# A change to a kernel

A Trainium2 kernel in raw Bass. Each change is traced through the code before it is run; then its result is given, and at the end why.

## The inputs

From the reference program:

~~~python
D_MODEL = 1024
BATCH = 1
SEQ = 1024
DEPTH = 2
DEC_BATCH = 8
DEC_SEQ = 4
PAST_LEN = 2048
PAGE_SIZE = 128
N_EVEN = (DEPTH + 1) // 2
N_ODD = DEPTH // 2
W_CONV = D_MODEL // 2
CONV_WIDTH = 31
N_HEADS = 8
HEAD_DIM = 64
KV_HEADS = 2
GROUP = N_HEADS // KV_HEADS
W_ATTN = N_HEADS * HEAD_DIM
KV_W = 2 * KV_HEADS * HEAD_DIM
CMP_STRIDE = 16
CMP_BLOCK = 2 * CMP_STRIDE
SEL_BLOCK = 64
N_SEL = 16
WINDOW = 512
Q_BLOCK = 128
W_POOL = D_MODEL
POOL_WINDOWS = (2, 4, 8, 16)
N_POOL_GROUPS = 4
POOL_GROUP_W = W_POOL // N_POOL_GROUPS
POOL_MAX = 16
LN_EPS = 1e-5
NEG_INF = -1e30
SEL_FORCE = 1e9
DEEPNORM_ALPHA = (2 * DEPTH) ** 0.25
DEEPNORM_BETA = (8 * DEPTH) ** -0.25
EVEN_SPLITS = (W_CONV, W_CONV, W_CONV, W_ATTN, KV_W, KV_W, KV_W, 3 * N_HEADS, W_ATTN)
E_IN = 3 * W_CONV + 2 * W_ATTN + 3 * KV_W + 3 * N_HEADS
kernel_name = 'hybrid_conv_nsa_pool_decoder_step'
~~~

The reference program's inputs, by name, type and shape:

~~~text
x_prompt: float32 [1, 1024, 1024]
x_sample: float32 [8, 4, 1024]
cache_kv_cmp: float32 [1, 160, 128, 2, 2, 64]
cache_kv_sel: float32 [1, 160, 128, 2, 2, 64]
state_win_kv: float32 [1, 8, 512, 2, 2, 64]
state_conv: float32 [1, 8, 30, 512]
state_pool: float32 [1, 8, 15, 1024]
page_table: int32 [8, 16]
w_in_even: float32 [1, 1024, 3352]
w_cmp: float32 [1, 32, 2, 2, 64]
conv_w: float32 [1, 31, 512]
conv_b: float32 [1, 512]
conv_ln_g: float32 [1, 512]
conv_ln_b: float32 [1, 512]
w_out_even: float32 [1, 1024, 1024]
w_in_odd: float32 [1, 1024, 2048]
w_pool_grp: float32 [1, 4, 256, 256]
pool_scale: float32 [1, 1024]
w_out_odd: float32 [1, 1024, 1024]
ln_g: float32 [2, 1024]
ln_b: float32 [2, 1024]
~~~

## The kernel

This version passes the check below. Parts that the changes do not touch are left out, as marked.

~~~python
from contextlib import ExitStack
import numpy as np
import concourse.bass as bass
from concourse import mybir
F32 = mybir.dt.float32
F32R = mybir.dt.float32r
BF16 = mybir.dt.bfloat16
I32 = mybir.dt.int32
ALU = mybir.AluOpType
ACT = mybir.ActivationFunctionType
AX = mybir.AxisListType.X
P = 128
D = 1024
SEQ = 1024
DB, DS = 8, 4
NSAMP = DB * DS
T = SEQ + NSAMP
CH = T // 3
KT = D // P
# ... lines 20 to 22 left out
HD = 64
GROUP = 4
# ... lines 25 to 43 left out
VW = PMAX - 1 + SEQ
VS = PMAX - 1 + DS
NM = 26
M_KV, M_Q, M_AG, M_G, M_BG = 8, 14, 18, 22, 23
NPAIR = 32
PAIRS = (0, 5, 5, 5, 5, 3, 3, 3, 3)
# ... lines 50 to 58 left out
def program(nc, x_prompt, x_sample, cache_kv_cmp, cache_kv_sel, state_win_kv, state_conv, state_pool, page_table,
# ... lines 60 to 63 left out
    with ctx:
# ... lines 65 to 67 left out
        def at(name, shape, dt, off):
            return nc.alloc_sbuf_tensor_at(name, shape, dt, offset=base + off)
# ... lines 70 to 74 left out
        PS = ctx.enter_context(nc.psum_tensor("PS", [P, 8, 512], F32))
# ... lines 76 to 78 left out
        Q = at("Q", [P, 4, T], F32, 67584)
# ... lines 80 to 104 left out
        ident = const("ident", [P, P])
# ... lines 106 to 128 left out
        X_IN = 16
# ... lines 130 to 133 left out
        (s_wh, s_wl, s_mm, s_ev, s_u, s_cv, s_conv) = sems(
# ... lines 135 to 162 left out
        VALUES, LAST_BANK = 5, 4
        def values_copied(eng):
            eng.wait_ge(s_tmv, VALUES)
# ... lines 166 to 202 left out
        def sp_program(sp):
# ... lines 204 to 206 left out
            for m in range(2, NM + 1):
# ... lines 208 to 226 left out
                if m == 25:
                    sp.wait_ge(s_ue, 2)
                    sp.dma_start(o_conv_p[0, 0], UROW[0:CW - 1, 0, :]).then_inc(s_urow, 16)
                    for b in range(DB):
                        sp.dma_start(o_conv_s[0, b, CW - 1 - DS:CW - 1], UROW[DS * b:DS * b + DS, 1, :]).then_inc(s_urow, 16)
            sp.wait_ge(s_gtok, 1)
            for t in range(DS):
                sp.dma_start(gate_dram[:, :, t, :], GTOK[t:NSAMP:DS, 8, :].rearrange("p (g c) -> p g c", c=3)).then_inc(s_gd, 16)
            sp.wait_ge(s_gd, 16 * DS)
# ... lines 236 to 242 left out
            for b in range(DB):
                sp.dma_start(o_win_s[0, b, WIN - DS:WIN].rearrange("t x g d -> t (x g d)"),
                             TM[DS * b:DS * b + DS, 8, 512:768]).then_inc(s_winst, 16)
# ... lines 246 to 254 left out
        def low(eng, m):
            n = width(m)
            eng.wait_ge(s_wh, m + 1)
            eng.tensor_tensor(WL[:, m % 2, :, 0:n], WRAW[:, m % 2, :, 0:n], WH[:, m % 2, :, 0:n].bitcast(F32),
                              ALU.subtract).then_inc(s_wl, 1)
        def pool_program(po):
            k = [0]
            def link(ins):
                k[0] += 1
                ins.then_inc(s_pool, 1)
                po.wait_ge(s_pool, k[0])
# ... lines 266 to 275 left out
            def gather(n):
                if n >= 2:
                    po.wait_ge(s_cpt, 8 * (n - 1))
                for b in range(4):
                    o = 8 + 8 * (n % 4) + 4 * (n // 4) + b
                    po.indirect_dma_start(out=XC[:, n % 2, b, :], out_offset=None, in_=cmp_quarters,
                                          in_offset=bass.IndirectOffsetOnAxis(ap=idx[:, o:o + 1], axis=0))\
                        .then_inc(s_xc[n % 2], 16)
# ... lines 284 to 287 left out
            def glu(i):
                po.wait_ge(s_ev, 2 + 2 * i + 2)
                po.tensor_tensor(U[:, i, CW - 1:UW], U[:, i, CW - 1:UW], SIG[:, 0:SEQ], ALU.mult)
                us = samples(U[:, i, UW:])[:, :, CW - 1:US]
                link(po.tensor_tensor(us, us, SIG[:, SEQ:T].rearrange("p (b t) -> p b t", b=DB), ALU.mult))
                po.tensor_copy(ULAST[:, i, 0:CW - 1], U[:, i, SEQ:UW])
                po.tensor_copy(ULAST[:, i, CW - 1:].rearrange("p (b t) -> p b t", b=DB), us).then_inc(s_u, 1)
            for m in range(1, LOW_DVE[0]):
# ... lines 296 to 298 left out
                if m < 8:
                    gather(m)
            po.wait_ge(s_vrow, X_IN + 48)
# ... lines 302 to 307 stand in the diff
            po.wait_ge(s_mean, 3)
            for kks in ((4, 6), (6, 8), (0, 4)):
                po.wait_ge(s_wh, NM + (2 if kks == (0, 4) else 1))
                high = WH[:, 0, 0:KT:2, :] if kks == (0, 4) else WHX[:, 2 * kks[0] - 8:2 * kks[1] - 8:2, :]
                ins = po.tensor_tensor(last_low(kks), WRAW[:, 0, kks[0]:kks[1], :], high.bitcast(F32), ALU.subtract)
# ... lines 313 to 319 stand in the diff
            for i in range(2):
                gated(i)
            pool_attention(po, link, gated)
            pool_late(po, link)
        def act_program(act):
            load_w(act, 0)
            act.dma_start(ROWS[0:CW, :], conv_w[0]).then_inc(s_rows, 16)
            for r, v in enumerate((conv_b, conv_ln_g, conv_ln_b)):
# ... lines 328 to 352 left out
            def evac(m):
                b0 = LAST_BANK if m == NM else 3 * (m % 2)
                three = PS[:, b0:b0 + 3, 0:CH]
                act.wait_ge(s_mm, m + 1)
                if m < M_KV and m % 2 == 0:
# ... lines 358 to 361 left out
                    act.activation(samples(U[:, i, UW:])[:, :, CW - 1:US],
                                   PS[:, b0 + 2, SEQ - 2 * CH:CH].rearrange("p (b t) -> p b t", b=DB),
                                   ACT.Copy).then_inc(s_ev, 1)
# ... lines 365 to 384 left out
                elif m == M_G:
                    act.wait_ge(s_rowst, X_IN + 32)
# ... lines 387 to 390 left out
                act.activation(out.rearrange("p (a c) -> p a c", a=3), three, f).then_inc(s_ev, 1)
            def square(n):
# ... lines 393 to 396 left out
                elif n >= NSQ:
                    act.wait_ge(s_sqs, X_IN + squared(n - NSQ))
# ... lines 399 to 416 left out
            for m in range(NM):
# ... lines 418 to 438 left out
                elif m == 23:
                    act.wait_ge(s_gt, 1)
                    act.activation(GTOK[:, 0:8, :], PS[:, 7, 0:192].rearrange("p (t g) -> p t g", g=24), ACT.Copy)
                    act.activation(GTOK[0:NSAMP, 8, :], PS[0:NSAMP, 7, 192:216], ACT.Copy).then_inc(s_gtok, 1)
# ... lines 443 to 456 left out
        def dve_program(v):
            k = [0]
            def link(ins):
                k[0] += 1
                ins.then_inc(s_dve, 1)
                v.wait_ge(s_dve, k[0])
            v.sem_inc(s_ev, 2)
# ... lines 464 to 514 left out
            def compress_prompt():
                v.wait_ge(s_ev, 2 + M_KV + 2)
# ... lines 517 to 526 left out
            def conv_samples():
# ... lines 528 to 543 left out
                v.sem_inc(s_cs, 1)
            TAPS = [(pair, t, i) for pair in range(2) for t in range(1, CW) for i in (2 * pair, 2 * pair + 1)]
            done = [0]
            def taps(n):
                for c in range(done[0], min(done[0] + n, len(TAPS))):
                    pair, t, i = TAPS[c]
# ... lines 550 to 556 left out
                    if done[0] % (2 * (CW - 1)) == 0:
                        v.wait_ge(s_cv, done[0])
                        v.sem_inc(s_conv, 2)
# ... lines 560 to 580 left out
            v.wait_ge(s_half, X_IN + 1)
# ... lines 582 to 589 left out
            def sum_squares(c):
                sq = [SQ[:, (4 * c + i) % NSQ, :] for i in range(4)]
                v.wait_ge(s_sq, 4 * c + 4)
                v.tensor_tensor(sq[1], sq[1], sq[0], ALU.add).then_inc(s_sqs, 1)
# ... lines 594 to 599 stand in the diff
            centre(2)
            sum_squares(1)
            sum_squares(2)
            for c in range(3):
                cols = slice(c * CH, c * CH + CH)
                v.wait_ge(s_stdc, c + 1)
# ... lines 606 to 617 stand in the diff
            def turn_small():
                pe.wait_ge(s_rows, 16 * 6)
                for i in range(4):
                    pe.transpose(PS[:, 7, 34 * i:34 * i + 34], ROWS[:, i * P:i * P + P], ident[0:34, 0:34])
                for x in range(2):
                    pe.transpose(PS[:, 7, 136 + 32 * x:168 + 32 * x], WCR[:, x * P:x * P + P], ident[0:32, 0:32])
                pe.transpose(PS[:, 7, 200:208], PSR[:, :], ident[0:8, 0:8]).then_inc(s_small, 1)
# ... lines 625 to 676 left out
            for a in range(2):
                if a == 0:
                    pe.wait_ge(s_xl, 16)
                for i in range(4):
                    ins = pe.transpose(PS[:, 6 + a, 120 * i:120 * i + 120], STC[:, a, i * P:i * P + P], ident[0:120, 0:120])
                ins.then_inc(s_small, 1)
            first(2, range(KT)).then_inc(s_mm, 1)
# ... lines 684 to 689 stand in the diff
                pe.wait_ge(s_sqs, X_IN + 3 * c + 3)
                if c == 2:
                    pe.wait_ge(s_stdc, 1)
                pe.matmul(PS[:, LN_BANK[1][c], 0:CH], meanm[:, :], SQ[:, (4 * c + 3) % NSQ, :], start=True, stop=True)\
                    .then_inc(s_sqr, 1)
            def one(m, between=()):
                pe.wait_ge(s_wl, m + 1)
                pe.wait_ge(s_ev, m + 1)
                pairs = PAIRS[m] if m < len(PAIRS) else 0
                halves = [(h * 3 * KT // (2 * pairs), sum(PAIRS[:m]) + h // 2, h % 2) for h in range(2 * pairs)]
# ... lines 700 to 724 left out
            pe.wait_ge(s_ev, 2 + M_Q)
# ... lines 726 to 737 left out
            for i in range(4):
                pe.transpose(PS[0:CW - 1, 6, i * P:i * P + P], ULAST[:, i, 0:CW - 1], ident[:, :])
                ins = pe.transpose(PS[0:NSAMP, 7, i * P:i * P + P], ULAST[:, i, CW - 1:], ident[:, :])
# ... lines 741 to 744 left out
            pe.transpose(PS[0:NCP, 6, 0:P], KCT[:, 1, 0:NCP], ident[:, :]).then_inc(s_vct, 1)
            one(M_G)
            one(23)
            pe.wait_ge(s_ev, 2 + M_G + 1)
            for tt in range(NTT):
                n = ntok(tt)
# ... lines 751 to 758 stand in the diff
            def last_block(kk, n):
                high = last_high((0, 4))[:, kk, :] if kk < 4 else last_high((4, 8))[:, kk - 4, :]
                low = last_low((0, 4))[:, kk, :] if kk < 4 else last_low((kk // 2 * 2, 0))[:, kk % 2, :]
# ... lines 762 to 766 left out
            pe.wait_ge(s_ev, 2 + NM - 1)
            for n in range(VALUES):
                if n == 4:
                    pe.wait_ge(s_stdc, 3)
                    for j, x in enumerate((3, 4, 5)):
                        ins = pe.transpose(PS[0:NSAMP, 7, j * P:j * P + P], KV[:, x, SEQ:T], ident[:, :])
                else:
                    if n == 3:
                        pe.wait_ge(s_ev, 2 + NM)
# ... lines 776 to 779 left out
                ins.then_inc(s_tmt, 1)
            pe.wait_ge(s_wl, NM + 1)
            pe.wait_ge(s_ev, 2 + NM)
# ... lines 783 to 788 left out
        (s_sc, s_nm, s_exp, s_rc, s_scl, s_tpt, s_pted, s_ptea, s_pv, s_om, s_oh, s_ol) = sems(
# ... lines 790 to 798 left out
        UNITS = [(qt, gp, br) for qt in (3, 2, 1, 0, 4, 5, 6, 7) for gp in range(2) for br in (SELBR, WINB, CMPB)]
        NP = 2 * len(UNITS)
        NO = 2 * (SEQ // P)
        QBD = at("QBD", [P, DB, 32], F32, 122496)
# ... lines 803 to 808 left out
        EMX, ENM, EDN, ERC = (SE[:, 27 + 4 * i:31 + 4 * i] for i in range(4))
        EDN2 = SE[:, 44:45]
        LOW = at("LOW", [P, 8], F32, 126624)
# ... lines 812 to 818 stand in the diff
        PTW = at("PTW", [P, 2, P], F32, 163584)
        M128, PC, PTC, OS = (TM[:, 2 * i:2 * i + 2, 512:640] for i in range(4))
        PTN = TM[0:NSAMP, 8, 256:768].rearrange("p (j r) -> p j r", j=2)[:, :, 0:P]
# ... lines 822 to 826 left out
        def window(b):
            return TM[:, 4 * (b % 2):4 * (b % 2) + 4, 0:256]
        (s_qbd, s_gr, s_cnm, s_cex, s_pcn, s_rank, s_snm, s_eex, s_ern, s_esc, s_pvb,
         s_xf, s_xe) = sems(
            "s_qbd", "s_gr", "s_cnm", "s_cex", "s_pcn", "s_rank", "s_snm", "s_eex",
            "s_ern", "s_esc", "s_pvb", "s_xf", "s_xe")
        s_wc = [s_wc0, s_wc1]
        s_ring = sems(*[f"s_ring{i}_{b}" for i in range(2) for b in range(4)])
        (s_pvq,) = sems("s_pvq")
        def key_tiles(u):
            qt, _, br = UNITS[u]
# ... lines 838 to 846 left out
        def mask_of(u):
            qt, _, br = UNITS[u]
# ... lines 849 to 856 left out
        for j in range(2 * NP):
            n = banks_each(j // 4)
            nxt = (nxt + n - 1) // n * n % NB
            row_waits.append(max(holder.get(nxt + i, -1) for i in range(n)))
# ... lines 861 to 871 left out
        PE_END, SOON, FREED, VALUES_READ, LANDS = 205, 140, 190, 315, 400
        BY_ROWS, WHOLE, BY_QUARTERS, BY_HALVES = "64 rows", "128 by 128", "32 columns", "64 columns"
        SWITCH, NEAR = 95, 150
        todo, about = {e: {} for e in ("PE", "DVE", "ACT", "POOL", "DMA")}, {}
        def step(engine, kind, what, ns, *after, mode=None):
            todo[engine].setdefault(kind, []).append(what)
            about[what] = (engine, kind, ns, [x for x in after if x], mode)
        def turn(kind, what, blocks, after, copied):
            step("PE", kind, what, 62 * blocks + 20, *after, mode=BY_ROWS)
            step("ACT", "P", ("ACT", what), 72 + 52 * blocks, (what, PE_END), *copied)
            step("DVE", "P", ("DVE", what), 65 + 67 * blocks, (what, PE_END), *copied)
        for p in range(NP):
            u, n = p // 2, nkeys(p // 2)
            step("PE", "S", ("S", p), max(70 + 1.67 * n, 220), *{(("M", w // 2, w % 2), SOON) for w in row_waits[2 * p:2 * p + 2] if w >= 0},
                 mode=BY_ROWS)
            for h in range(2):
# ... lines 888 to 894 stand in the diff
            fresh = TURNS[ts[0]][1] == 0 and TURNS[ts[0]][0] % 3 == 0
            step("PE", "V", ("V", k), 457 * len(ts), (("ACT", ("T", k)), 195), (("DVE", ("T", k)), 165),
                 (("O", u // 3 - 1), 215) if fresh and k else None, mode=BY_HALVES)
        for n in range(NO):
            step("DVE", "O", ("O", n), 335, (("V", last_turn[3 * n + 2]), VALUES_READ))
        for i in range(12):
            step("PE", "D", ("D", i), 482, mode=WHOLE)
        step("ACT", "B", ("gate",), 3600, (("D", 11), PE_END))
        for i in range(2, 4):
            step("POOL", "G", ("gated", i), 2430)
# ... lines 905 to 911 stand in the diff
            step("PE", "X", x, ns, bank7[0], *after, mode=mode)
            if x[0] != "pv" or x[2] == PV_PARTS - 1:
                BANK7.append(x)
        def take(engine, x, ns, *after):
            step(engine, "X", ("take", x), ns, (x, PE_END), *after)
            bank7[0] = (("take", x), SOON)
        def copied(x):
            return (("ACT", x), SOON), (("DVE", x), SOON)
        fill(("csc",), 640)
        step("DVE", "X", ("cmax",), 900, (("csc",), PE_END), (("D", 11), PE_END))
        step("ACT", "X", ("cexp",), 750, (("cmax",), 100))
        bank7[0] = (("cexp",), SOON)
        step("DVE", "X", ("cnorm",), 900, (("cexp",), 100))
        fill(("gs",), 440, (("cnorm",), SOON), mode=WHOLE)
        take("DVE", ("gs",), 1500)
        fill(("pct",), 330, (("take", ("gs",)), SOON), mode=WHOLE)
        take("ACT", ("pct",), 380)
        def gather(a, q, b, *after):
            step("POOL", "X", ("gather", a, q, b), 1250, *after)
            step("DMA", "L", ("land", a, q, b), 1700, (("gather", a, q, b), 1200))
        def windows(n, *after):
            step("DMA", "W", ("windows", n), 3400, *after)
        for b in range(4):
            gather(0, 0, b, (("gated", 3), 100))
        for b in range(4):
            gather(0, 1, b, (("H", 3), 100))
        for a in range(2):
# ... lines 939 to 963 stand in the diff
            fill(("new", a), 200)
            take("DVE", ("new", a), 500)
            step("DVE", "X", ("low", a), 330, (("take", ("new", a)), 0))
            for k in range(3):
                step("ACT", "X", ("sexp", a, k), 1162 if k < 2 else 920, (("low", a), 100))
            step("DVE", "X", ("srec", a), 420, (("sexp", a, 2), 150))
            for k in range(2):
                step("POOL", "X", ("sscale", a, k), 810 if k else 2080, (("srec", a), 100))
            for i in range(6):
                fill(("pt", a, i), 490 if i < 5 else 230, (("sscale", a, i // 4), 160), mode=WHOLE)
                take("ACT", ("pt", a, i), 600 if i < 5 else 370)
            for k in range(PV_PARTS):
                fill(("pv", a, k), (1705, 900, 900, 900, 915, 915)[k],
# ... lines 977 to 995 left out
        for x, (_, _, _, after, _) in about.items():
# ... lines 997 to 1006 left out
        for x in about:
            for y, _ in behind[x]:
                ahead[y].append(x)
        while ready:
            x = ready.pop()
            remains[x] = about[x][2] + max([0] + [lag + remains[y] for y, lag in behind[x]])
            for y in ahead[x]:
                missing[y] -= 1
# ... lines 1015 to 1022 stand in the diff
            first = None
            for e in todo:
                may = []
                for kind, line in todo[e].items():
                    for x in line[:1] if kind != "P" else [y for y in line if y[1] == turned_last[0]]:
                        _, _, ns, after, mode = about[x]
                        after = list(after)
                        if e == "PE" and kind in "TK" and turned_last[0]:
                            after += copied(turned_last[0])
                        if all(y in end for y, _ in after):
                            begin = max([now[e] + (SWITCH if mode != pe_mode and e == "PE" else 0)] + [end[y] + lag for y, lag in after])
                            may.append((begin, remains[x] + PREFER.get((e, kind), 0), kind, x))
# ... lines 1035 to 1037 left out
                begin, _, kind, x = max([m for m in may if m[0] <= soonest + NEAR], key=lambda m: m[1] - m[0])
                if first is None or soonest < first[0]:
                    first = (soonest, begin, e, kind, x)
            _, begin, e, kind, x = first
            now[e] = end[x] = begin + about[x][2]
            order[e].append(x)
            todo[e][kind].remove(x)
            if e == "PE":
# ... lines 1046 to 1052 stand in the diff
                return s_cex, 2
            return s_xe, filled[x] - (filled[x] > filled[("csc",)])
        def scores_of(p, h):
            u, b0 = p // 2, row_bank[2 * p + h]
            return flat(PS[:, b0:b0 + banks_each(u), :])[:, 0:nkeys(u)]
        def stat(p, h):
            return 2 * (p % 6) + h
        def rows_of(b):
            return slice(32 * (b % 4), 32 * (b % 4) + 32)
        def pair_rows(pair):
            return slice(64 * pair, 64 * pair + 64)
        def bank7_filled(x):
            return filled[x] - len([y for y in BANK7[:filled[x]] if y[0] == "pv"])
        def pe_attention(pe, last_block):
            def turn_free(x):
                if turn_no[x]:
                    pe.wait_ge(s_ptea, turn_no[x])
                    pe.wait_ge(s_pted, turn_no[x])
            def turn_halves(c, rows, x):
                for a in range(2):
                    half = slice(64 * a, 64 * a + 64)
                    ins = pe.transpose(PS[0:rows, 4 + a, c:c + 64], x[half, :], ident[half, half])
                return ins
            def values(k):
                x = ("T", k)
                pe.wait_ge(s_ptea, turn_no[x] + 1)
                pe.wait_ge(s_pted, turn_no[x] + 1)
                for j, t in enumerate(PAIRED[k]):
# ... lines 1081 to 1085 left out
                    kt = key_tiles(u)[i]
                    for h in range(2):
                        hb = HD * h
# ... lines 1089 to 1093 left out
            def bank7_free(x):
                if filled[x] > 1:
                    pe.wait_ge(*emptied(BANK7[filled[x] - 2]))
            def sample(x):
                if x[0] == "csc":
                    pe.wait_ge(s_qbd, 1)
                    pe.wait_ge(s_kcts, 1)
                    for b in range(DB):
                        ins = pe.matmul(PS[rows_of(b), 7, b // 4 * P:b // 4 * P + NCS], QBD[:, b, :], KCTS[:, b, 0:NCS],
                                        start=True, stop=True)
                    ins.then_inc(s_xf, 1)
                elif x[0] == "gs":
                    bank7_free(x)
# ... lines 1107 to 1110 left out
                    ins.then_inc(s_xf, 1)
                elif x[0] == "pct":
                    bank7_free(x)
                    pe.wait_ge(s_pcn, 4)
# ... lines 1115 to 1136 stand in the diff
                    for n, keys in enumerate((KV[:, 2, SEQ:T], KV[:, 4, SEQ:T])):
                        for b in range(4 * x[1], 4 * x[1] + 4):
                            ins = pe.matmul(PS[rows_of(b), 7, n * NSAMP:n * NSAMP + NSAMP], QBD[:, b, :], keys, start=True, stop=True)
                    ins.then_inc(s_xf, 1)
                elif x[0] == "pt":
                    _, a, i = x
                    bank7_free(x)
                    pe.wait_ge(s_esc, 2 * a + i // 4 + 1)
                    if i < 5:
                        for c in range(4):
                            p = SS[:, (4 * i + c) * P:(4 * i + c + 1) * P] if i < 4 else SW[:, c * P:c * P + P]
                            ins = pe.transpose(PS[:, 7, P * c:P * c + P], p, ident[:, :])
# ... lines 1149 to 1151 left out
                    ins.then_inc(s_xf, 1)
                elif x[0] == "pv":
                    _, a, part = x
                    if part == 0:
                        bank7_free(("pv", a, PV_PARTS - 1))
                    if part > 3:
                        for b in range(4):
                            pe.wait_ge(s_ring[4 * (part - 4) + b], 16 * (3 * a + 3))
                    if part == 3:
                        for i in range(2):
                            pe.wait_ge(s_wc[i], X_IN + 16 * (3 * a + 3))
                    four = range(4 * a, 4 * a + 4)
# ... lines 1164 to 1187 left out
                elif x[0] == "ot":
                    bank7_free(x)
                    pe.transpose(PS[:, 7, 0:P], OS[:, x[1], :], ident[:, :]).then_inc(s_xf, 1)
            values_copied(pe)
            for ev in order["PE"]:
                if ev == ("T", 0):
                    pe.wait_ge(s_ev, 2 + NM + 1)
                if ev[0] == "S":
# ... lines 1196 to 1200 left out
                    for b in range(0, nk, 512):
                        w = min(512, nk - b)
                        for h in range(2):
                            hb, j = HD * h, 2 * p + h
                            if b == 0 and row_waits[j] >= 0:
                                pe.wait_ge(s_nm, row_waits[j] + 1)
                            keys = {SELBR: KV[hb:hb + HD, 2, :], WINB: KV[hb:hb + HD, 4, :], CMPB: KCT[hb:hb + HD, 0, :]}[br]
                            ins = pe.matmul(PS[:, row_bank[j] + b // 512, 0:w], Q[hb:hb + HD, g, tok(qt)],
# ... lines 1209 to 1211 left out
                elif ev[0] == "T":
                    pe.wait_ge(s_scl, 4 * TURNS[PAIRED[ev[1]][-1]][0] + 4)
                    turn_free(ev)
                    for j, t in enumerate(PAIRED[ev[1]]):
                        u, i = TURNS[t]
                        cols = NCP if UNITS[u][2] == CMPB else P
                        for h in range(2):
# ... lines 1219 to 1224 stand in the diff
                    if ev[1] == 0:
                        pe.wait_ge(s_wl, NM + 2)
                    ins = last_block(ev[1] // 3, ev[1] % 3)
# ... lines 1228 to 1231 left out
                    pe_out_part(pe, 0, ev[1], range(FIRST_KK))
                else:
                    sample(ev)
# ... lines 1235 to 1240 stand in the diff
            rows, k = NCP if UNITS[u][2] == CMPB else P, len(PAIRED[x[1]])
            out = PT[x[1] % 2][0:rows, 0:k, 0:512].rearrange("p t (x a q) -> p t x a q", a=2, q=64)
            ins = copy(out[:, :, :, a, :], PS[0:rows, 4 + a, 0:256 * k].rearrange("p (t x q) -> p t x q", t=k, q=64))
            ins.then_inc(sem, 1)
        def act_attention(act, evac):
            copy = lambda o, i: act.activation(o, i, ACT.Copy)
# ... lines 1247 to 1252 left out
            def sample(x):
# ... lines 1254 to 1258 left out
                elif x[0] == "sexp":
                    _, a, k = x
                    act.wait_ge(s_snm, a + 1)
# ... lines 1262 to 1274 stand in the diff
                        for i in range(2):
                            ins = copy(turned(16 + 2 * i, 2), PS[:, 7, 256 * i:256 * i + 256].rearrange("p (j r) -> p j r", j=2))
                    else:
                        act.wait_ge(s_winst, X_IN + 16 * (1 + DB))
                        ins = copy(PTN[:, :, :], PS[0:NSAMP, 7, 0:256].rearrange("p (j r) -> p j r", j=2))
                    ins.then_inc(s_xe, 1)
            for ev in order["ACT"]:
# ... lines 1282 to 1285 left out
                elif ev[0] == "ACT":
                    evacuate_turn(act, copy, ev[1], 0, s_ptea)
# ... lines 1288 to 1293 left out
        def dve_attention(v, link):
# ... lines 1295 to 1304 left out
            def sample(x):
                if x[0] == "cmax":
                    v.wait_ge(s_mm, NM + 1)
                    v.wait_ge(s_xf, filled[("csc",)])
# ... lines 1309 to 1318 left out
                elif x == ("take", ("gs",)):
                    v.wait_ge(s_gr, 32)
                    link(v.memset(M32[:, :, :], 0.0))
                    v.wait_ge(s_xf, filled[("gs",)])
# ... lines 1323 to 1353 left out
                elif x[0] == "take":
# ... lines 1355 to 1360 left out
                    v.wait_ge(s_xf, bank7_filled(x))
# ... lines 1362 to 1374 left out
                    else:
                        for h in range(2):
                            hb = HD * h
# ... lines 1378 to 1382 left out
            for ev in order["DVE"]:
                if ev[0] == "M":
                    _, p, h = ev
                    u = p // 2
                    if u >= 3 and h == 0:
                        v.wait_ge(s_tpt, turn_no[("T", last_turn[u - 3])] + 1)
# ... lines 1389 to 1395 left out
                elif ev[0] == "O":
                    qt, gp, _ = UNITS[3 * ev[1]]
# ... lines 1398 to 1411 left out
            v.wait_ge(*emptied(BANK7[-1]))
            v.sem_inc(s_done_attn, 1)
        (s_masks,) = sems("s_masks")
        def pool_masks(po, link):
            po.wait_ge(s_urow, X_IN + 16 * (1 + DB))
# ... lines 1417 to 1424 left out
            po.sem_inc(s_masks, 1)
            po.wait_ge(s_vrow, X_IN + 48)
# ... lines 1427 to 1432 left out
            po.sem_inc(s_masks, 1)
        def pool_attention(po, link, gated):
            def gather(q, b):
                o = 8 + 8 * q + b
                po.indirect_dma_start(out=RING[:, q % 2, b % 4, :], out_offset=None, in_=sel_quarters,
                                      in_offset=bass.IndirectOffsetOnAxis(ap=idx[:, o:o + 1], axis=0))\
                    .then_inc(s_ring[4 * (q % 2) + b % 4], 16)
            scaled_pairs = 0
            for ev in order["POOL"]:
# ... lines 1442 to 1452 left out
                elif ev[0] == "sscale":
                    _, a, i = ev
# ... lines 1455 to 1460 left out
                elif ev[0] == "gated":
                    gated(ev[1])
                elif ev[0] == "gather":
                    _, a, q, b = ev
# ... lines 1465 to 1471 stand in the diff
                        po.wait_ge(s_al, 4)
                    else:
                        po.wait_ge(s_ya, 4)
                    gather(q % 4, b)
# ... lines 1476 to 1479 left out
                    po.tensor_copy(XH[:, i, :], Y[:, i, :]).then_inc(s_ah, 1)
        def sp_windows(sp, pair):
            for b in (2 * pair, 2 * pair + 1):
# ... lines 1483 to 1503 stand in the diff
            v.tensor_copy(TCOL, TI[:, 5:6])
            link(v.tensor_copy(C4, TI[:, 0:4]))
            v.tensor_scalar(WM4, C4, TCOL, NEG, ALU.is_le, ALU.mult)
            link(v.tensor_scalar(NM4, C4, TCOL, NEG, ALU.is_gt, ALU.mult))
            new = NEWM[:, :, :].rearrange("p a (b t) -> p (a b) t", t=DS)
            link(v.tensor_tensor(new, new, NM4.unsqueeze(1).to_broadcast([P, 2 * DB, DS]), ALU.add))
        (s_prep,) = sems("s_prep")
        def pool_prep(po, link):
            po.iota(TI[:, 0:4], pattern=[[1, 4]], base=0, channel_multiplier=0)
            po.iota(TI[:, 4:5], pattern=[[0, 1]], base=0, channel_multiplier=1)
            new = NEWM[:, :, :].rearrange("p a (b t) -> p a b t", t=DS)
            link(po.memset(NEWM[:, :, :], 0.0))
            link(po.affine_select(out=new, in_=new, compare_op=ALU.is_ge, fill=NEG, base=0,
                                  pattern=[[P, 2], [-32, DB], [0, DS]], channel_multiplier=1))
            po.affine_select(out=new, in_=new, compare_op=ALU.is_ge, fill=NEG, base=31,
                             pattern=[[-P, 2], [32, DB], [0, DS]], channel_multiplier=-1).then_inc(s_prep, 1)
# ... lines 1520 to 1536 left out
        TILES = (0, 1, 2, 3, 4, 5, 8, 6, 7)
# ... lines 1538 to 1542 left out
        R = [at("R0", [P, 3, D], F32, 134144), at("R1", [P, 3, D], F32, 139520)]
# ... lines 1544 to 1550 left out
        def wait_out(eng, layer, name, value):
            eng.wait_ge(OUT[name], value + (LEFT[name] if layer else 0))
        def wait_wol(eng, layer, kk):
            if layer:
                wait_out(eng, 1, "wol", kk + 1)
            else:
                eng.wait_ge(*((OUT["wod"], kk + 1) if kk < 4 else (OUT[("wol", "wod")[kk % 2]], kk // 2 - 1 + 4 * (kk % 2))))
# ... lines 1558 to 1562 left out
        def sp_out_loads(sp, layer):
# ... lines 1564 to 1569 left out
            if layer == 0:
# ... lines 1571 to 1581 left out
                for kk in range(4, KT):
# ... lines 1583 to 1586 left out
                    for h in range(2):
                        r0 = WC + (GROUP * h + kk - 4) * HD
                        sp.dma_start(raw_out(0, kk)[HD * h:HD * h + HD, :], W_OUT[0][r0:r0 + HD, :]).then_inc(s[f"wor{kk % 4}"], 16)
# ... lines 1590 to 1605 left out
        def sp_out_tiles(sp, layer):
            s = OUT
            for tt, tile in enumerate(TILES):
# ... lines 1609 to 1613 left out
                sp.dma_start(RES_OUT[layer](tile), R[layer][0:n, tt % 3, :]).then_inc(s[f"st{tt % 3}"], 16)
# ... lines 1615 to 1635 left out
        def pool_out_samples(po, layer):
            po.wait_ge(*((s_ml, KT) if layer else (s_ol, NTT)))
            po.memset(XS[:, :, 0:NSAMP].bitcast(F32), 0.0).then_inc(OUT["xs"], 1)
            for i, x in enumerate((XH, XL)):
                po.tensor_copy(XS[:, :, NSAMP * (i + 1):NSAMP * (i + 2)], x[:, :, SEQ:T]).then_inc(OUT["xs"], 1)
# ... lines 1641 to 1654 left out
        def pe_out_part(pe, layer, tt, kks):
            tile, b0 = TILES[tt], out_bank(layer, tt)
# ... lines 1657 to 1669 left out
        def pe_out_samples(pe, layer, tt):
            b0 = out_bank(layer, tt)
# ... lines 1672 to 1679 left out
        def pe_out_last(pe, layer, tt):
            tile, b0 = TILES[tt], out_bank(layer, tt)
# ... lines 1682 to 1687 left out
        def pe_out(pe, layer):
            s = OUT
            def turn(tt):
                n = ntok(TILES[tt])
                wait_out(pe, layer, "aff", tt + 1)
                if tt >= 2:
                    wait_out(pe, layer, "xl", 2 * (tt - 1))
                for hf in range(2):
                    for j in range(4):
                        ins = pe.transpose(PS[:, 4 + 2 * (tt % 2) + hf, j * P:j * P + n],
                                           R[layer][0:n, tt % 3, (4 * hf + j) * P:(4 * hf + j + 1) * P], ident[0:n, 0:n])
                    ins.then_inc(s["xt"], 1)
# ... lines 1700 to 1732 left out
        def dve_out(v, link, layer):
# ... lines 1734 to 1742 left out
            for tt in range(NTT):
                n, b0 = ntok(TILES[tt]), out_bank(layer, tt)
# ... lines 1745 to 1784 left out
            if layer == 0:
                v.memset(V[:, :, 0:PMAX - 1], 0.0).then_inc(s_hist, 1)
                v.sem_inc(s_ev2, 2)
# ... lines 1788 to 1808 left out
        V = at("V", [P, KT, VW + DB * VS], F32, 67584)
# ... lines 1810 to 1831 left out
        def sp_mixer(sp):
# ... lines 1833 to 1836 left out
            for m in range(2, NM2):
# ... lines 1838 to 1842 left out
                if m == VLAST_AFTER + 2:
                    sp.wait_ge(s_ve, 2)
                    sp.dma_start(o_pool_p[0, 0], VROW[0:PMAX - 1, 0, :]).then_inc(s_vst, 16)
                    for b in range(DB):
                        sp.dma_start(o_pool_s[0, b, PMAX - 1 - DS:PMAX - 1], VROW[DS * b:DS * b + DS, 1, :]).then_inc(s_vst, 16)
# ... lines 1848 to 1856 left out
        def pe_mixer(pe):
# ... lines 1858 to 1866 left out
            def one(slot):
                b0 = 3 * slot
# ... lines 1869 to 1874 left out
            def two(pair):
                for slot in range(2):
                    pe.wait_ge(s_wl2, pair * 2 + (slot + 1))
                    pe.wait_ge(s_ev2, pair * 2 + (slot + 1))
# ... lines 1879 to 1914 left out
        def act_mixer(act):
# ... lines 1916 to 1923 left out
            for m in range(NM2):
                b0 = 3 * (m % 2)
# ... lines 1926 to 1945 left out
                if m == VLAST_AFTER + 2:
# ... lines 1947 to 1950 left out
                    for ct in range(2):
                        act.activation(D0H[:, ct, 0:SEQ], V[:, ct, PMAX - 1:VW], ACT.Copy)
                        act.activation(D0H[:, ct, SEQ:T].rearrange("p (b t) -> p b t", b=DB),
                                       samples(V[:, ct, VW:])[:, :, PMAX - 1:VS], ACT.Copy).then_inc(s_d0h, 1)
            for ct in range(2, KT):
                act.wait_ge(s_d, ct + 1)
                act.activation(XH[:, ct, 0:SEQ], V[:, ct, PMAX - 1:VW], ACT.Copy)
                act.activation(XH[:, ct, SEQ:T].rearrange("p (b t) -> p b t", b=DB),
                               samples(V[:, ct, VW:])[:, :, PMAX - 1:VS], ACT.Copy).then_inc(s_dh, 1)
# ... lines 1960 to 1976 left out
        def dve_mixer(v, link):
            for i in range(3):
                wait_out(v, 0, f"st{i}", 16 * (NTT // 3))
            v.sem_inc(s_ve2, 1)
# ... lines 1981 to 1989 left out
            v.sem_inc(s_sti, 1)
            n = VW + DB * VS
            for ct in range(KT):
# ... lines 1993 to 1996 left out
                v.tensor_copy(VLAST[:, ct, 15:47].rearrange("p (b t) -> p b t", b=DB),
                              samples(V[:, ct, VW:])[:, :, PMAX - 1:VS]).then_inc(s_vl, 1)
# ... lines 1999 to 2010 left out
            v.sem_inc(s_pooled, 1)
# ... lines 2012 to 2015 left out
            for ct in range(2):
                v.wait_ge(s_d0h, ct + 1)
                v.tensor_tensor(D0L[:, ct, 0:SEQ], V[:, ct, PMAX - 1:VW], D0H[:, ct, 0:SEQ].bitcast(F32), ALU.subtract)
                v.tensor_tensor(D0L[:, ct, SEQ:T].rearrange("p (b t) -> p b t", b=DB),
                                samples(V[:, ct, VW:])[:, :, PMAX - 1:VS],
                                D0H[:, ct, SEQ:T].bitcast(F32).rearrange("p (b t) -> p b t", b=DB), ALU.subtract).then_inc(s_d0l, 1)
            v.wait_ge(s_mm2, NM2)
            v.sem_inc(s_d, KT)
            def low_pooled(ct):
                v.wait_ge(s_dh, ct - 1)
                v.tensor_tensor(XL[:, ct, 0:SEQ], V[:, ct, PMAX - 1:VW], XHf[:, ct, 0:SEQ], ALU.subtract)
                v.tensor_tensor(XL[:, ct, SEQ:T].rearrange("p (b t) -> p b t", b=DB),
                                samples(V[:, ct, VW:])[:, :, PMAX - 1:VS],
                                XHf[:, ct, SEQ:T].rearrange("p (b t) -> p b t", b=DB), ALU.subtract).then_inc(s_dl, 1)
            def gated(ct):
# ... lines 2031 to 2056 left out
        def sp_late(sp):
            sp_windows_again(sp)
            sp_out_loads(sp, 0)
            sp.wait_ge(s_winst, X_IN + 16 * (1 + DB))
# ... lines 2061 to 2088 left out
        def _(sp):
            sp_program(sp)
        @block.gpsimd
        def _(po):
            pool_program(po)
        @block.scalar
        def _(act):
            act_program(act)
        @block.vector
        def _(v):
            dve_program(v)
        @block.tensor
        def _(pe):
# ... lines 2102 to 2122 left out
~~~

## The check

Each version is built for the chip and then run in the instruction-level simulator with its race detector on. The run must end, and the outputs must be finite and agree with the reference within bounds. A version can fail by a data race, a semaphore race, a deadlock, NaN or inf, wrong values, a read of memory that it has not written, or a refusal by the build. The simulator fills memory that was never written with NaN and refuses most reads of bytes that still belong to an earlier tile.

## Change 1, to the kernel above

~~~diff
--- before.py
+++ after.py
@@ -302,6 +302,7 @@
             po.wait_ge(s_conv, 2)
             po.wait_ge(s_cs, 1)
             po.tensor_tensor(SUM[:, :], Y[:, 0, :], Y[:, 1, :], ALU.add).then_inc(s_half, 1)
+            pool_prep(po, link)
             for m in range(LOW_DVE[1], NM):
                 po.wait_ge(s_wl, m)
                 low(po, m)
@@ -313,7 +314,7 @@
                 if kks != (4, 6):
                     ins.then_inc(s_wl, 1)
             pool_masks(po, link)
-            pool_prep(po, link)
+            pool_queries(po, link)
             def gated(i):
                 po.wait_ge(s_ys, i + 1)
                 po.tensor_tensor(Y[:, i, :], Y[:, i, :], AG[i][:, :], ALU.mult).then_inc(s_ya, 1)
@@ -594,6 +595,7 @@
                 v.tensor_tensor(sq[3], sq[3], sq[2], ALU.add).then_inc(s_sqs, 1)
                 v.wait_ge(s_sqs, X_IN + 3 * c + 2)
                 v.tensor_tensor(sq[3], sq[3], sq[1], ALU.add).then_inc(s_sqs, 1)
+            dve_prep(v, link)
             centre(0)
             centre(1)
             sum_squares(0)
@@ -606,12 +608,10 @@
                 link(v.reciprocal(RSTD[:, c, :], RSTD[:, c, :]))
                 for i in range(4):
                     v.tensor_tensor(Y[:, i, cols], Y[:, i, cols], RSTD[:, c, :], ALU.mult).then_inc(s_yn, 1)
-            dve_prep(v, link)
             v.wait_ge(s_wl, NM + 2)
             for n in range(VALUES):
                 v.wait_ge(s_tmt, n + 1)
                 v.tensor_copy(*value_rows(n)).then_inc(s_tmv, 1)
-            dve_queries(v, link)
             dve_late(v, link)
         def pe_program(pe):
             pe.wait_ge(s_const, 1)
@@ -684,6 +684,10 @@
             pe.wait_ge(s_const, 2)
             def mean(c):
                 pe.wait_ge(s_sum, X_IN + 1)
+                if c == 1:
+                    pe.wait_ge(s_gtok, 1)
+                elif c == 2:
+                    pe.wait_ge(s_ev, 2 + 24)
                 pe.matmul(PS[:, LN_BANK[0][c], 0:CH], meanm[:, :], SUM[:, c * CH:(c + 1) * CH], start=True, stop=True)\
                     .then_inc(s_mean, 1)
             def variance(c):
@@ -751,8 +755,6 @@
                 ins = pe.transpose(PS[0:n, 7, 24 * tt:24 * tt + 24], G[:, tok(tt)], ident[0:24, 0:24])
             ins.then_inc(s_gt, 1)
             pe.wait_ge(s_vc, 1)
-            pe.wait_ge(s_gtok, 1)
-            pe.wait_ge(s_ev, 2 + 24)
             one(24, ((2, mean, 0), (2, mean, 1), (2, mean, 2), (6, variance, 0)))
             pe.wait_ge(s_yc, 3)
             one(25, ((1, variance, 1), (2, variance, 2)))
@@ -812,7 +814,7 @@
         GSM = at("GSM", [P, P], F32, 192480)
         LEFT_SCORES = at("LEFT_SCORES", [P, 2, NFREE], F32, 196096)
         RING = at("RING", [P, 2, 4, 1024], F32, 126720)
-        KTS = [at(f"KTS{i}", [P, 512], F32, o) for i, o in enumerate((114048, 116096, 101376, 103424))]
+        KTS = [at(f"KTS{i}", [P, 2, 512], F32, o) for i, o in enumerate((114048, 101376))]
         SS = at("SS", [P, PAST + NSAMP], F32, 192480)
         SW = at("SW", [P, WIN + NSAMP], F32, 200800)
         PTS = at("PTS", [P, 8, P], F32, 159488)
@@ -888,7 +890,7 @@
                 step("DVE", "M", ("M", p, h), 80 + 1.042 * n, (("S", p), PE_END), (("T", last_turn[u - 3]), FREED) if u >= 3 else None)
                 step("ACT", "E", ("E", p, h), 277 + 0.84 * n, (("M", p, h), 125))
             step("DVE", "R", ("R", p), 75 if UNITS[u][2] != CMPB else 280, (("E", p, 1), 125))
-            step("POOL", "C", ("C", p), 650 + 1.67 * n, (("R", p), 175))
+            step("POOL", "C", ("C", p), 650 + 1.67 * n, (("R", p), 175), (("gated", 3), 0) if p == 0 else None)
         for k, ts in enumerate(PAIRED):
             u = TURNS[ts[-1]][0]
             turn("T", ("T", k), 4 * len(ts), ((("C", 2 * u), 160), (("C", 2 * u + 1), 160), (("gate",), SOON) if k == 0 else None), ((("V", k - 2), VALUES_READ),) if k >= 2 else ())
@@ -905,7 +907,7 @@
         for i in range(4):
             step("POOL", "A", ("cast", i), 1060, (("D", 11), PE_END), (("gated", 3), 100))
             step("DVE", "H", ("H", i), 1570, (("cast", i), 100))
-        BANK7 = []
+        BANK7, keys_read, KEYS_READ = [], {}, {}
         D_END = (("D", 11), 2500)
         bank7 = [None]
         def fill(x, ns, *after, mode=BY_QUARTERS):
@@ -939,25 +941,31 @@
             step("DVE", "X", ("rank", a), 1300)
         for a in range(2):
             four = range(4 * a, 4 * a + 4)
-            def key_tile(b, i):
-                fill(("kt", b, i), 490, (("land", a, i, b), LANDS) if i < 4 else (("windows", 3 * a + b // 2 % 2), LANDS), mode=WHOLE)
-                take("ACT", ("kt", b, i), 490)
+            def key_pair(b, i):
+                x = ("K", b, i)
+                lands = [(("land", a, i, b + j), LANDS) for j in range(2)] if i < 4 else [(("windows", 3 * a + b // 2 % 2), LANDS)]
+                KEYS_READ[x] = keys_read.get(b // 2 % 2)
+                turn("K", x, 8, lands, ((keys_read[b // 2 % 2], 190),) if b // 2 % 2 in keys_read else ())
+            def scores(x, ns, pairs):
+                fill(x, ns, *[(y, SOON) for b, i in pairs for y in (("ACT", ("K", b, i)), ("DVE", ("K", b, i)))])
+                for b, i in pairs:
+                    keys_read[b // 2 % 2] = x
             def window_scores(pair):
                 if pair:
-                    windows(3 * a + 1, (("kt", four[1], 4), 2500))
+                    windows(3 * a + 1, (("K", four[0], 4), 2500))
                 else:
                     windows(3 * a, (("pv", 0, 3), 2500) if a else D_END)
-                for b in four[2 * pair:2 * pair + 2]:
-                    key_tile(b, 4)
-                fill(("scw", a, pair), 900)
+                key_pair(four[2 * pair], 4)
+                scores(("scw", a, pair), 900, [(four[2 * pair], 4)])
                 take("DVE", ("scw", a, pair), 1000)
             window_scores(0)
             for i in range(4):
-                for b in four:
-                    key_tile(b, i)
+                for b in (four[0], four[2]):
+                    key_pair(b, i)
                     if i < 2:
-                        gather(a, i + 2, b, (("kt", b, i), 260))
-                fill(("sc", a, i), 900)
+                        gather(a, i + 2, b, (("K", b, i), 260))
+                        gather(a, i + 2, b + 1, (("K", b, i), 260))
+                scores(("sc", a, i), 900, [(four[0], i), (four[2], i)])
                 take("DVE", ("sc", a, i), 620, (("rank", a), 130))
                 if i == 2:
                     window_scores(1)
@@ -1015,8 +1023,9 @@
                 if not missing[y]:
                     ready.append(y)
         assert len(remains) == len(about)
-        PREFER = {("ACT", "P"): 57000, ("DVE", "H"): -58000, ("DVE", "M"): -3000, ("DVE", "P"): 21000, ("DVE", "R"): -15000,
-                  ("DVE", "W"): -49000, ("PE", "S"): -9000, ("PE", "T"): 38000, ("PE", "V"): -2000, ("PE", "X"): -17000}
+        PREFER = {("ACT", "P"): 15000, ("ACT", "X"): -19000, ("DVE", "H"): -90000, ("DVE", "P"): -11000, ("DVE", "W"):
+                  -48000, ("PE", "S"): -6000, ("PE", "T"): 67000, ("PE", "V"): 6000, ("POOL", "C"): 28000, ("POOL",
+                  "X"): -7000}
         order = {e: [] for e in todo}
         now, end, turned_last, pe_mode = dict.fromkeys(todo, 0), {}, [None], WHOLE
         while any(todo[e][k] for e in todo for k in todo[e]):
@@ -1046,7 +1055,7 @@
                 pe_mode = about[x][4]
                 if kind in "TK":
                     turned_last[0] = x
-        turn_no = {x: n for n, x in enumerate([x for x in order["PE"] if x[0] == "T"])}
+        turn_no = {x: n for n, x in enumerate([x for x in order["PE"] if x[0] in ("T", "K")])}
         filled = {x: n + 1 for n, x in enumerate(BANK7)}
         def emptied(x):
             if x == ("csc",):
@@ -1115,22 +1124,14 @@
                     for a in range(2):
                         ins = pe.transpose(PS[:, 7, a * P:a * P + P], PC[:, a, :], ident[:, :])
                     ins.then_inc(s_xf, 1)
-                elif x[0] == "kt":
-                    _, b, i = x
-                    bank7_free(x)
-                    if i < 4:
-                        pe.wait_ge(s_ring[4 * (i % 2) + b % 4], 16 * (3 * (b // 4) + i // 2 + 1))
-                    else:
-                        pe.wait_ge(s_wc[b % 2], X_IN + 16 * (3 * (b // 4) + b // 2 % 2 + 1))
-                    for c in range(4):
-                        k = RING[:, i % 2, b % 4, c * 256:c * 256 + P] if i < 4 else window(b)[:, c, 0:P]
-                        ins = pe.transpose(PS[:, 7, c * P:c * P + P], k, ident[:, :])
-                    ins.then_inc(s_xf, 1)
                 elif x[0] in ("sc", "scw"):
                     bank7_free(x)
                     b0 = 4 * x[1] + (2 * x[2] if x[0] == "scw" else 0)
+                    keys_turned = turn_no[("K", b0 if x[0] == "scw" else b0 + 2, 4 if x[0] == "scw" else x[2])] + 1
+                    pe.wait_ge(s_ptea, keys_turned)
+                    pe.wait_ge(s_pted, keys_turned)
                     for b in range(b0, b0 + (2 if x[0] == "scw" else 4)):
-                        ins = pe.matmul(PS[rows_of(b), 7, :], QBD[:, b, :], KTS[b % 4][:, :], start=True, stop=True)
+                        ins = pe.matmul(PS[rows_of(b), 7, :], QBD[:, b, :], KTS[b // 2 % 2][:, b % 2, :], start=True, stop=True)
                     ins.then_inc(s_xf, 1)
                 elif x[0] == "new":
                     bank7_free(x)
@@ -1219,6 +1220,20 @@
                             for gl in range(2):
                                 ins = turn_halves(256 * j + 64 * (2 * h + gl), cols, probs(u, 2 * gl + h, i * P, cols))
                     ins.then_inc(s_tpt, 1)
+                elif ev[0] == "K":
+                    _, b, i = ev
+                    if i == 4:
+                        pe.wait_ge(s_wc[0], X_IN + 16 * (3 * (b // 4) + b // 2 % 2 + 1))
+                        pe.wait_ge(s_wc[1], X_IN + 16 * (3 * (b // 4) + b // 2 % 2 + 1))
+                    else:
+                        for j in range(2):
+                            pe.wait_ge(s_ring[4 * (i % 2) + (b + j) % 4], 16 * (3 * (b // 4) + i // 2 + 1))
+                    turn_free(ev)
+                    for j in range(2):
+                        for c in range(4):
+                            k = RING[:, i % 2, (b + j) % 4, c * 256:c * 256 + P] if i < 4 else window(b + j)[:, c, 0:P]
+                            ins = turn_halves(256 * j + 64 * c, P, k)
+                    ins.then_inc(s_tpt, 1)
                 elif ev[0] == "V":
                     values(ev[1])
                 elif ev[0] == "D":
@@ -1235,6 +1250,12 @@
         def evacuate_turn(eng, copy, x, a, sem):
             n = turn_no[x]
             eng.wait_ge(s_tpt, n + 1)
+            if x[0] == "K":
+                if KEYS_READ[x]:
+                    eng.wait_ge(s_xf, filled[KEYS_READ[x]])
+                out = KTS[x[1] // 2 % 2][:, :, :].rearrange("p j (c a q) -> p j c a q", a=2, q=64)[:, :, :, a, :]
+                copy(out, PS[:, 4 + a, :].rearrange("p (j c q) -> p j c q", j=2, q=64)).then_inc(sem, 1)
+                return
             if x[1] >= 2:
                 eng.wait_ge(s_pv, x[1] - 1)
             u = TURNS[PAIRED[x[1]][0]][0]
@@ -1262,13 +1283,11 @@
                     half = (PAST + NSAMP) // 2
                     t, i, total = ((SS[:, 0:half], 2, EDN[:, 2:3]), (SS[:, half:], 2, EDN2[:, :]), (SW[:, :], 3, EDN[:, 3:4]))[k]
                     act.activation(t, t, ACT.Exp, bias=ENM[:, i:i + 1], scale=-1.0, accum_out=total).then_inc(s_eex, 1)
-                elif x[0] == "take" and x[1][0] in ("pct", "kt", "pt"):
+                elif x[0] == "take" and x[1][0] in ("pct", "pt"):
                     x = x[1]
                     act.wait_ge(s_xf, bank7_filled(x))
                     if x[0] == "pct":
                         ins = copy(PTC[:, :, :], PS[:, 7, 0:2 * P].rearrange("p (a r) -> p a r", a=2))
-                    elif x[0] == "kt":
-                        ins = copy(KTS[x[1] % 4][:, :], PS[:, 7, :])
                     elif x[2] < 4:
                         ins = copy(turned(4 * x[2], 4), PS[:, 7, :].rearrange("p (j r) -> p j r", j=4))
                     elif x[2] == 4:
@@ -1465,7 +1484,7 @@
                     if q >= 4:
                         po.wait_ge(s_pvq, 5 * a + q - 2)
                     elif q >= 2:
-                        po.wait_ge(s_xf, bank7_filled(("kt", b, q - 2)))
+                        po.wait_ge(s_tpt, turn_no[("K", b // 2 * 2, q - 2)] + 1)
                     elif a:
                         po.wait_ge(*((s_pvb, 1) if q else (s_pvq, 5)))
                     elif q:
@@ -1483,21 +1502,21 @@
                 sp.dma_start(window(b), state_win_kv[0, b].rearrange("(p k) x g d -> p k (x g d)", p=P)).then_inc(s_wc[b % 2], 16)
         def sp_windows_again(sp):
             for a in range(2):
-                sp.wait_ge(s_xf, bank7_filled(("kt", 4 * a + 1, 4)))
+                sp.wait_ge(s_tpt, turn_no[("K", 4 * a, 4)] + 1)
                 sp_windows(sp, 2 * a + 1)
                 sp.wait_ge(s_pvq, 5 * a + 1)
                 sp_windows(sp, 2 * a)
                 if a == 0:
                     sp.wait_ge(s_pvq, 4)
                     sp_windows(sp, 2)
-        def dve_queries(v, link):
-            v.wait_ge(s_tmt, 5)
-            link(v.memset(QBD[:, :, :], 0.0))
+        def pool_queries(po, link):
+            po.wait_ge(s_tmt, 5)
+            link(po.memset(QBD[:, :, :], 0.0))
             for h in range(2):
                 hb = HD * h
-                ins = v.tensor_copy(QBD[hb:hb + HD, :, 16 * h:16 * h + 16].rearrange("p b (g t) -> p b g t", g=GROUP),
-                                    Q[hb:hb + HD, :, SEQ:T].rearrange("p g (b t) -> p b g t", t=DS))
-            ins.then_inc(s_qbd, 1)
+                link(po.tensor_copy(QBD[hb:hb + HD, :, 16 * h:16 * h + 16].rearrange("p b (g t) -> p b g t", g=GROUP),
+                                    Q[hb:hb + HD, :, SEQ:T].rearrange("p g (b t) -> p b g t", t=DS)))
+            po.sem_inc(s_qbd, 1)
         def dve_prep(v, link):
             v.wait_ge(s_prep, 1)
             link(v.tensor_scalar(TI[:, 5:6], TI[:, 4:5], 3, None, ALU.bitwise_and))
~~~

### Trace

1. The diff, hunk by hunk.
- Pool: `pool_prep` moves up to just after the SUM add. `pool_queries` (new, on Pool) follows `pool_masks`.
- DVE: `dve_prep` moves up before `centre(0)`. `dve_queries` is gone.
- PE `mean(c)`: c=1 waits `s_gtok`, c=2 waits `s_ev` 26. The two waits before `one(24)` are gone.
- KTS: four [P,512] buffers become two [P,2,512] at 114048 and 101376.
- Scheduler: step ("C",0) also follows ("gated",3); `keys_read` and `KEYS_READ` are new; "kt" fills of bank 7 become "K" turns in banks 4 and 5; PREFER has new numbers; `turn_no` counts T and K.
- PE: the "kt" branch goes, "sc"/"scw" wait on `s_ptea`/`s_pted`, and a K branch is added on `s_tpt`.
- `evacuate_turn` gets a K branch on `s_tpt`, `s_xf` and `s_ptea`/`s_pted`; the ACT "kt" copy goes.
- Pool gathers and SP windows wait on `s_tpt` instead of `s_xf`.

2. `mean` waits. `one(24)` writes banks 0 to 2 and itself waits `s_ev` >= 25, which is evacuations 0 to 22. Bank 7 holds the gate transposes until `s_gtok`; banks 3 to 5 hold group 23 until `s_ev` 26. `LN_BANK` is left out. `mean(0)` has no new wait, which suits bank 6, last used by the KCT transpose and covered by `s_vc` 1. Both counts come from ACT work that already precedes group 24, so no cycle arises. Whether the c=1 and c=2 banks match those two waits is not printed.

3. Moved prep. `pool_prep` writes TI and NEWM after `s_conv` 2, while DVE may still run the second pair of taps. `dve_prep` waits `s_prep` 1, set earlier on Pool with no dependence on `centre`. Deadlock? No: Pool needs `s_conv` and `s_cs` there, both raised before the DVE reaches `dve_prep`. The offsets of TI, NEWM, C4 and RSTD are left out, so aliasing cannot be settled.

4. `pool_queries`. Each instruction goes through `link`, so `sem_inc(s_qbd, 1)` follows completed copies; this covers the Trainium skill's warning that consecutive Pool instructions do not order the Q7 cores. Q is written by ACT; PE waits `s_ev` 2+NM before n=3 and Pool waits `s_tmt` 5, so the read is ordered. Can `s_tmt` 5 be reached while Pool has not run `gated(0)`? The printed needs include `s_stdc` 3, `s_ev` and `s_wl`, and Pool has already supplied its `s_wl` increments. No printed wait of that chain is on `s_ya`. The operands are in SBUF, legal for Pool.

5. K turn geometry. `turn_halves(256 * j + 64 * c, P, k)` with j=0..1, c=0..3 covers columns 0 to 511 of bank 4 (a=0) and bank 5 (a=1), one bank each, so the two row tiles never share a bank. The copy places (j,c,a,q) at column 128c+64a+q of KTS[.., j], the same order as the old full transpose. The matmul reads `KTS[b // 2 % 2][:, b % 2, :]`; b=0,1,2,3 map to bytes 114048, 116096, 101376, 103424, as before.

6. First turn on banks 4 and 5. Only ("T",0) waits `s_ev` 2+NM+1. Could a K precede it? The first K needs windows(0): D11+2500+3400+400, about 6300 ns after D11. T0 needs the gate, about 3800 ns after D11, and C0/C1 behind gated 3. T0 appears earlier in the model, though the whole order cannot be formed by hand.

7. DMA handshakes. K(0,4) waits both `s_wc` for 16 more, K(2,4) for 32, K(4,4) for 64: the old counts. SP waits `turn_no[("K", 4 * a, 4)] + 1`, after both windows of the pair were read. Pool's gather for q=2,3 waits the K that read slot q-2; `b // 2 * 2` gives an existing key. These close.

8. KTS reuse. The evacuation of a K must follow the scores that last read its KTS:
`if KEYS_READ[x]: eng.wait_ge(s_xf, filled[KEYS_READ[x]])`.
Is `filled` the value of `s_xf` at that fill? `filled` numbers all of BANK7, and `fill` appends the last part of each "pv" there. Elsewhere waits on `s_xf` for late fills use `bank7_filled(x)`, which subtracts the "pv" entries before x. The take on DVE does: `v.wait_ge(s_xf, bank7_filled(x))`. So a pv does not raise `s_xf`; the plain uses, `filled[("csc",)]` and `filled[("gs",)]`, come before any pv. The body of pv is partly left out, but that subtraction in the passing code fixes the count, since otherwise those takes would read a fill too early.

9. Numbers for a=0. From the printed fills: csc 1, gs 2, pct 3, scw(0,0) 4, sc(0,0) 5, sc(0,1) 6, sc(0,2) 7, scw(0,1) 8, sc(0,3) 9, new 10, pt 11 to 16, pv(0) 17. Here `filled` equals `s_xf` up to 16. K(0,0) waits 4 and is met by scw(0,0). K(2,0) has KEYS_READ None, as nothing read KTS1 yet. K(0,1) waits 5. All are met.

10. Numbers for a=1. The pv loop stands inside the same `for a` body, so pv(0) is in BANK7 before scw(1,0). K(4,4) has KEYS_READ sc(0,3), value 9, met. scw(1,0) then has `filled` 18, while `s_xf` becomes 17 when it is done. Any further fills hidden in the omitted lines shift both numbers alike.

11. Next, K(4,0): `b // 2 % 2` is 0, so KEYS_READ is scw(1,0). ACT and DVE wait for `s_xf` >= 18. The increment from 17 to 18 is the next non-pv fill, sc(1,0), since kind "X" on PE is taken in list order. sc(1,0) first executes `pe.wait_ge(s_ptea, keys_turned)` with the turn of K(6,0), which is later than K(4,0) among the K turns. `s_ptea` cannot reach that before ACT copies K(4,0); DVE is blocked alike, and so `s_pted` is held back too. Each side waits for the other.

12. Could another fill supply the missing count? PE's X list is FIFO, and nothing between scw(1,0) and sc(1,0) is in it. Other PE kinds raise `s_sc`, `s_tpt`, `s_pv` or `s_mm`, not `s_xf`. The cycle is closed on every schedule, because scw(1,0) and the two K steps of slot 0 have a fixed order of dependence.

13. Weighing. The unprinted offsets and LN_BANK leave a possible race in the moved prep, the moved QBD write or the relaxed mean waits, met earlier if it existed. The over-count of one in `filled[KEYS_READ[x]]` is certain: from the second half of the samples, ACT, DVE and PE wait on each other. The forecast is a deadlock.

Verdict before the run: it deadlocks (chance of passing: 4 in 100).

### Result

The version deadlocked.

~~~text
DeadlockException: Deadlock detected!
simulate(): machine quiescent with 7 timeline(s) still parked — deadlock:
  Core 0: PE waits for ACT, ACT waits for PE.
  The program has branches, so an instruction said to be still to come may never run.
  Core 0: PE is stuck at I-10535 (EventSemaphore, just before kernel.py:1083): s_ptea (Sem171) is 89 and must be >= 90. ACT I-2243 (Activation, kernel.py:1267) would add 1, but ACT is stuck at it; 10 more instructions would add to it.
  Core 0: ACT is stuck at I-2243 (Activation, kernel.py:1267): s_xf (Sem187) is 18 and must be >= 19. PE I-10629 (Matmult, kernel.py:1134) would add 1, but comes 84 instructions after I-10535, where PE is stuck; 12 more instructions would add to it.
  Core 0: SP is stuck at I-287 (DMACopy, kernel.py:1502): s_pvq (Sem197) is 5 and must be >= 6. PE I-10839 (Matmult, kernel.py:1187) would add 1, but comes 266 instructions after I-10535, where PE is stuck; 4 more instructions would add to it.
  Core 0: DVE is stuck at I-4550 (TensorCopy, kernel.py:1257): s_xf (Sem187) is 18 and must be >= 19. PE I-10629 (Matmult, kernel.py:1134) would add 1, but comes 84 instructions after I-10535, where PE is stuck; 12 more instructions would add to it.
  Core 0: PL is stuck at I-1143 (RegisterMove, just before kernel.py:1456): s_tpt (Sem169) is 90 and must be >= 93. PE I-10551 (Matmult, kernel.py:1083) would add 1, but comes 16 instructions after I-10535, where PE is stuck; 9 more instructions would add to it.
~~~

## Trying a fix

Steps 8 to 11 found this. ACT at 1267 and DVE at 1257 need `s_xf` 19 and see 18; PE needs `s_ptea` 90 and sees 89. A likely left-out fill raises the trace's 18 and 17 by one. The repair subtracts pv entries through `bank7_filled`; no other printed `s_xf` wait has the slip.

~~~diff
--- before.py
+++ after.py
@@ -1253,5 +1253,5 @@
             if x[0] == "K":
                 if KEYS_READ[x]:
-                    eng.wait_ge(s_xf, filled[KEYS_READ[x]])
+                    eng.wait_ge(s_xf, bank7_filled(KEYS_READ[x]))
                 out = KTS[x[1] // 2 % 2][:, :, :].rearrange("p j (c a q) -> p j c a q", a=2, q=64)[:, :, :, a, :]
                 copy(out, PS[:, 4 + a, :].rearrange("p (j c q) -> p j c q", j=2, q=64)).then_inc(sem, 1)
~~~

For `scw(1,0)` the count becomes 18, which `s_xf` already has, so ACT and DVE can copy the turn and PE goes on. Each later wait equals the increment of the scores that last read the buffer, so reuse stays ordered. The pv fills before csc, gs and every first-half score number none, so earlier waits stay the same. The risk is a second fault, in the second half of the samples or in unprinted offsets, that the deadlock hid. Chance of passing: 86 in 100.

The patched version passed the check.

The run confirms that the count was the whole of the deadlock and that no second fault hid behind it for the check; the patched version was not run on a chip. The patch cures the fault: the K copies still wait for the scores that last read their KTS buffer, now by the count that `s_xf` takes. It gives up no overlap and no part of the change. The left-out fill named as likely is a guess, and the patch does not rest on it.

## Why change 1 failed

A wait has to ask for the value that its semaphore holds once the awaited step is done, or for a later one that covers that step and is reached without the waiter. The rule comes from the code's own count: `filled` numbers every BANK7 entry, one "pv" per half among them, while `bank7_filled` takes those out. Before the change no printed copy into KTS used the raw number. The ACT copy of a "kt" waited on `bank7_filled(x)`, and the order of the bank 7 fills kept it behind the scores that had read the buffer.

A chip would hang too (not run): the Trainium skill names unsatisfiable semaphore waits as a cause of kernel hangs.

The trace in hindsight. Steps 8 to 11 decided it. Step 11 closes the cycle at a later wait than the one where PE stopped: "sc(1,0) first executes `pe.wait_ge(s_ptea, keys_turned)`". That wait would need at least 91. Nor is it the first thing that sc(1,0) does: `bank7_free(x)` stands before it. PE parked earlier, at 90, in `turn_free` of the turn after K(4,0), as its place just before the transposes of `turn_halves` shows. Step 12's list of what the other PE kinds raise rests partly on left-out lines; the message names the matmul at line 1134, that of the scores, as the next increment of `s_xf`. Step 10 took its numbers from the printed fills alone; the run shows the equal shift that the step allowed for. Steps 2, 3 and 6 left doubts over `LN_BANK`, the offsets and T0's order. The patched version keeps those lines and passed, so the check finds no fault there. Step 8 inferred the "pv" count from `bank7_filled`, since the "pv" body is partly left out.

To carry over. When a new wait takes its value from a table that numbers buffer uses, check which numbered uses increment the awaited semaphore, and leave the others out of the count. Recount past the first entry that does not increment it, here in the second half of the samples.
